# A change to a kernel

A Trainium2 kernel in raw Bass. Each change is traced through the code before it is run; then its result is given, and at the end why.

## The inputs

From the reference program:

~~~python
D_MODEL = 1024
BATCH = 1
SEQ = 512
DEPTH = 2
ATTN_HEADS = 8
HEAD_DIM = 64
ATTN_WIDTH = ATTN_HEADS * HEAD_DIM
DILATED_PATTERNS = ((128, 1), (512, 4), (2048, 16))
REL_BUCKETS = 32
REL_MAX_DISTANCE = 1024
SSD_HEADS = 16
SSD_HEADDIM = 64
SSD_INNER = SSD_HEADS * SSD_HEADDIM
SSD_GROUPS = 2
SSD_STATE = 128
SSD_XBC = SSD_INNER + 2 * SSD_GROUPS * SSD_STATE
SSD_CONV = 7
SSD_CHUNK = 128
SC_WIDTH = 512
SC_CONV = 3
MIX_WIDTH = ATTN_WIDTH + SSD_INNER + SC_WIDTH
N_IN = 3 * ATTN_WIDTH + SSD_INNER + SSD_XBC + 2 * SSD_HEADS + 3 * SC_WIDTH
D_FF = 2816
FFN_CONV = 3
EPS = 1e-6
NEG_INF = -1e30
kernel_name = "hybrid_dilated_ssd_shortconv_encoder"
_drawn_inputs = setup_inputs
def setup_inputs(seed: int = 0) -> dict:
    key = jax.random.key(seed)
    ks = jax.random.split(key, 24)
    nrm = lambda k, shape: jax.random.normal(k, shape, jnp.float32)
    dt0 = jnp.exp(jax.random.uniform(ks[8], (DEPTH, 2, SSD_HEADS), jnp.float32,
                                     math.log(1e-3), math.log(1e-1)))
    return {
        "x": nrm(ks[0], (BATCH, SEQ, D_MODEL)),
        "rel_table": 0.5 * nrm(ks[1], (REL_BUCKETS, ATTN_HEADS)),
        "norm1_g": 1.0 + 0.1 * nrm(ks[2], (DEPTH, D_MODEL)),
        "w_in": nrm(ks[3], (DEPTH, D_MODEL, N_IN)) * D_MODEL ** -0.5,
        "q_norm_g": 1.0 + 0.1 * nrm(ks[4], (DEPTH, HEAD_DIM)),
        "k_norm_g": 1.0 + 0.1 * nrm(ks[5], (DEPTH, HEAD_DIM)),
        "ssd_conv_w": nrm(ks[6], (DEPTH, SSD_CONV, SSD_XBC)) * SSD_CONV ** -0.5,
        "ssd_conv_b": 0.01 * nrm(ks[7], (DEPTH, SSD_XBC)),
        "ssd_dt_bias": dt0 + jnp.log(-jnp.expm1(-dt0)),
        "ssd_a_log": jnp.log(jax.random.uniform(ks[9], (DEPTH, 2, SSD_HEADS), jnp.float32, 1.0, 16.0)),
        "ssd_d": 1.0 + 0.1 * nrm(ks[10], (DEPTH, SSD_HEADS)),
        "ssd_norm_g": 1.0 + 0.1 * nrm(ks[11], (DEPTH, SSD_INNER)),
        "sc_conv_w": nrm(ks[12], (DEPTH, SC_CONV, SC_WIDTH)) * SC_CONV ** -0.5,
        "sc_conv_b": 0.01 * nrm(ks[13], (DEPTH, SC_WIDTH)),
        "w_out": nrm(ks[14], (DEPTH, MIX_WIDTH, D_MODEL)) * MIX_WIDTH ** -0.5,
        "norm2_g": 1.0 + 0.1 * nrm(ks[15], (DEPTH, D_MODEL)),
        "ffn_w_up": nrm(ks[16], (DEPTH, D_MODEL, 2 * D_FF)) * D_MODEL ** -0.5,
        "ffn_conv_w": nrm(ks[17], (DEPTH, FFN_CONV, 2 * D_FF)) * FFN_CONV ** -0.5,
        "ffn_conv_b": 0.01 * nrm(ks[18], (DEPTH, 2 * D_FF)),
        "ffn_w_down": nrm(ks[19], (DEPTH, D_FF, D_MODEL)) * D_FF ** -0.5,
    }
def setup_inputs(seed=0):
    import zlib
    import numpy as np
    out = dict(_drawn_inputs(seed))
    spreads = {}
    factors = {'q_norm_g': 6.744,
     'k_norm_g': 5.996,
     'ssd_conv_b': 3.958,
     'sc_conv_b': 8.0,
     'ffn_conv_b': 6.478}
    for name, (base, spread) in spreads.items():
        noise = np.random.default_rng([zlib.crc32(name.encode()), seed]).standard_normal(out[name].shape)
        drawn = base * np.exp(spread * noise) if base else spread * noise
        out[name] = __import__('jax').numpy.asarray(drawn.astype(out[name].dtype))
    for name, factor in factors.items():
        out[name] = (out[name] * factor).astype(out[name].dtype)
    return out
~~~

## The kernel

This version passes the check below. Parts that the changes do not touch are left out, as marked.

~~~python
import math
from contextlib import ExitStack
import numpy as np
import concourse.bass as bass
from concourse import mybir
F32, F32R = mybir.dt.float32, mybir.dt.float32r
ACT, ALU = mybir.ActivationFunctionType, mybir.AluOpType
P = 128
D_MODEL, SEQ, DEPTH = 1024, 512, 2
HEADS, HEAD_DIM = 8, 64
PATTERNS = ((128, 1), (512, 4), (2048, 16))
BUCKETS, MAX_DISTANCE = 32, 1024
SSD_HEADS, SSD_GROUPS = 16, 2
# ... lines 14 to 20 left out
DOWN_C = -(-FF_T // KT)
# ... lines 22 to 39 left out
XBC_ORDER = (8, 9, 10, 11, 0, 1, 2, 3, 4, 5, 6, 7)
CHUNKS = ([("qk", n) for n in range(8)] + [("dt", 0)] + [("v", j) for j in range(4)] + [("xbc", n) for n in XBC_ORDER]
# ... lines 42 to 44 left out
POS = {c: i for i, c in enumerate(CHUNKS)}
SLOTS = CHUNKS[POS["sc", 0]:POS["o2", 0]]
TILES = ([("qk", n) for n in range(8)] + [("dt", 0)] + [("xbc", n) for n in XBC_ORDER] + [("sc", j) for j in range(12)]
         + [("z", t) for t in range(8)] + [("o1", m) for m in range(8)] + [("o2", h) for h in range(16)] + [("up", j) for j in range(2 * FF_T)] + [("down", m) for m in range(KT)])
def _tile_banks():
    place, used, last = {}, {0: 0, 1: 0, 7: 0}, 1
    for kind, i in TILES:
        if kind in ("xbc", "o2", "up"):
            last = (1, 7, 0)[{"xbc": XBC_ORDER.index(i) if kind == "xbc" else 0, "o2": i, "up": i + 1}[kind] % 3]
        else:
            last = 1 - last % 7
        place[kind, i] = last, used[last]
        used[last] += 1
    return place, used
TILE_BANK, BANK_USES = _tile_banks()
XBC_BANK7 = sum(TILE_BANK["xbc", n][0] == 7 for n in XBC_ORDER)
# ... lines 61 to 66 left out
GROUP_AT = (2, 13)
SEG_AT = {GROUP_AT[h // 8] + h % 8 + (1 if h % 8 < 3 else 2): h for h in range(SSD_HEADS)}
WEIGH_AT = {GROUP_AT[h // 8] + 2 + h % 8: h for h in range(SSD_HEADS)}
PAIR_AT = {GROUP_AT[t // 4] + 4 + 2 * (t % 4): t for t in range(SSD_HEADS // 2)}
# ... lines 71 to 73 left out
        self.handle, self.per, self.now = handle, per, now
    def at(self, k):
        return self.handle, self.now[0] * self.per + k
class Steps:
    def __init__(self, eng, sem):
        self.eng, self.sem, self.n = eng, sem, 0
# ... lines 80 to 83 left out
def build_trunk(nc, a):
# ... lines 85 to 90 left out
        for n, at, shape, dt in parts:
# ... lines 92 to 98 left out
    def sem(name, per=0):
        return Count(ctx.enter_context(nc.semaphore(name)), per, now)
# ... lines 101 to 127 left out
    rm = region("region_m", 107,
# ... lines 129 to 138 left out
                ("e", 74, [P, 2, 2, SEQ], F32), ("mh_sc", 82, [P, 4, SEQ], F32R), ("ml_sc", 90, [P, 4, SEQ], F32R),
# ... lines 140 to 147 left out
    Q, K, XC, BC, V, QKSQ = (rm[n] for n in ("q_raw", "k_raw", "xc", "bc", "v", "qk_sq"))
    PTS, S, PR, BIAS = (rm[n] for n in ("probs_t", "scores", "probs", "bias_t"))
    QHI, QLO, KHI, KLO = (rm[n] for n in ("q_high", "q_low", "k_high", "k_low"))
    XT, SIN, BT, ER, EA, E = (rm[n] for n in ("x_tok", "s_in", "b_tok", "exp_rows", "exp_cs", "e"))
    HEAD_E = (E[:, 0, :, :], E[:, 1, :, :], rm["e_third"][:, :, :], SQ[:, :, :])
    SCC, CX, SCA, SCP, Z = (rm[n] for n in ("sc_c", "sc_cx", "sc_acc", "sc_prod", "z"))
    FHI, FLO, FG, FV, FS, FP = (rm[n] for n in ("ff_hi", "ff_lo", "ff_gate", "ff_val", "ff_silu", "ff_prod"))
    def mixed(part, k):
        if k < 8:
            return rm[f"m{part}_{('at', 'sc')[k // 4]}"][:, k % 4, :]
        return (rh[f"m{part}_ssd0"] if k < 12 else rm[f"m{part}_ssd1"])[:, k % 4, :]
# ... lines 159 to 161 left out
    def bank(i):
        return BANK[:, i, :]
# ... lines 164 to 175 left out
    bias_stored = sem("bias_stored")
    bias_landed = [sem(f"bias_landed{i}", 32) for i in range(4)]
    w_landed = [sem("w_landed0"), sem("w_landed1")]
    w_hi, w_lo, w_used = sem("w_hi", NCH), sem("w_lo", NCH), sem("w_used", NCH)
    evac = {b: sem(f"evac{b}", BANK_USES[b]) for b in BANK_USES}
    dve_step = sem("dve_step")
    sq_done, sq_added, ss_done = sem("sq_done", 16), sem("sq_added", 14), sem("ss_done", 4)
    ln_done, root_done, square_done = sem("ln_done", 4), sem("root_done", 4), sem("square_done", 1)
    n_hi, n_lo = sem("n_hi", 16), sem("n_lo", 16)
    y_sq, y_tree, y_hi, y_lo = sem("y_sq", 8), sem("y_tree", 4), sem("y_hi", 8), sem("y_lo", 8)
    x_part, x_added, o2_first = sem("x_part", 8), sem("x_added", 8), sem("o2_first", 8)
    qk_sq, qk_ss, qk_ln, qk_root, qk_norm = (sem(n, 8) for n in ("qk_sq_done", "qk_ss", "qk_ln", "qk_root", "qk_norm"))
    qk_high, qk_low = sem("qk_high", 8), sem("qk_low", 8)
    dt_row, r_col = sem("dt_row", 1), sem("r_col", 1)
    xbc_scaled, up_scaled, sca_scaled = sem("xbc_scaled", 12), sem("up_scaled", 2 * FF_T), sem("sca_scaled", 4)
    v_copied = sem("v_copied", 4)
    tap_first, tap_done, silu_done = sem("tap_first", 12), sem("tap_done", 12 * 5), sem("silu_done", 3)
    cx_tap, sca_done, sc_hi, sc_lo = sem("cx_tap", 4), sem("sca_done", 8), sem("sc_hi_done", 4), sem("sc_lo_done", 4)
    at_qk, at_neg, at_exp, at_p = (sem(n, UNITS) for n in ("at_qk", "at_neg", "at_exp", "at_p"))
    at_tr, at_ptc = sem("at_tr", UNITS), sem("at_ptc", UNITS)
    at_pv, at_hi, at_lo = sem("at_pv", UNITS), sem("at_hi", 4), sem("at_lo", 4)
    dt_tr, dt_x, dt_e, dt_w, dt_ln, a_exp, dt_done, lndt_done, da_done = (
        sem(n, 1) for n in ("dt_tr", "dt_x", "dt_e", "dt_w", "dt_ln", "a_exp", "dt_done", "lndt_done", "da_done"))
# ... lines 199 to 205 stand in the diff
    z_done = sem("z_done", 2)
    ff_tap, ff_silu, ff_hi, ff_lo = sem("ff_tap", 2 * FF_T), sem("ff_silu_done", FF_T), sem("ff_hi_done", FF_T), sem("ff_lo_done", FF_T)
    def head_e(h):
        return HEAD_E[h % 4]
    def par(col, n=1):
        return PAR[:, now[0], col:col + n]
    def column(d, h):
        return d * DIR + h
    def direction_chunk(j):
        d, i = j % 2, j // 2
        return d, (i if d == 0 else QT - 1 - i)
    block = ctx.enter_context(nc.Block())
    @block.sync
    def _(sp):
        x_rows = a["x_t"].rearrange("(k p) s -> p k s", p=P)
        par_rows = a["params"].rearrange("l p n -> p l n")
        def load_x(i):
            sp.dma_start(X[:, 2 * i:2 * i + 2, :], x_rows[:, 2 * i:2 * i + 2, :]).then_inc(x_landed[i].handle, 16)
        sp.dma_start(PAR[:, :, 0:PA_CONV7], par_rows[:, :, 0:PA_CONV7]).then_inc(gains_landed.handle, 16)
        load_x(0)
        def bias(h):
            rows = bass.AP(scratch.tensor, h * COPIES * REL + P - 1, [[REL - 8, P // 8], [REL - 1, 8], [1, TOEP]])
            sp.dma_start(BIAS[:, h % 4, :], rows)\
# ... lines 229 to 239 left out
        def head_rows(h):
            grp, n = h // 8, h % 8
            if h == 0:
                sp.wait_ge(*rows_stored.at(32))
                sp.wait_ge(*at_pv.at(UNITS))
            if n % 4 == 3:
                sp.wait_ge(*st_mm.at(6 * grp + 6))
            if h >= 4:
                sp.wait_ge(*y_mm.at(2 * ((h - 4) // 2) + 2))
            rows = bass.AP(sum_rows.tensor, h * SEQ, [[0, P], [DIR * SEQ, 2], [1, SEQ]])
            sp.dma_start(head_e(h), rows).then_inc(rows_landed[h % 4].handle, 16)
        def pair_exps(t):
            if t >= 2:
                sp.wait_ge(*y_read.at(t - 1))
            for d in range(2):
                rows = bass.AP(sum_rows.tensor, (2 * DIR + DIR * d + 2 * t) * SEQ + (P, 0)[d], [[SEQ, 2], [0, 64], [1, SEQ - P]])
                sp.dma_start(EA[:, t % 2, d, :], rows).then_inc(ea_landed[t % 2].handle, 16)
        for layer in range(DEPTH):
            now[0] = layer
            for pos, (kind, i) in enumerate(CHUNKS):
                if kind == "dt":
                    g = layer * NCH + pos
                    sp.wait_ge(w_lo.handle, g - 1)
                    sp.dma_start(W[:, g % 2, 0:512].rearrange("p (a n) -> p a n", a=2),
                                 a["w_dt"][2 * layer:2 * layer + 2, :, :].rearrange("a p n -> p a n"))\
                        .then_inc(w_landed[g % 2].handle, 16)
                elif kind in ("o1", "o2"):
                    load(pos, a["w_out"], layer * 2 * KT + OUT_ORDER.index((i, int(kind[1]) - 1)))
                elif kind == "up":
                    load(pos, a["w_up"], layer * 2 * FF_T + i)
                elif kind == "dn":
                    last = i % DOWN_C == DOWN_C - 1
                    load(pos, a["w_down"], layer * DOWN_C * KT + i, (FF_T - (DOWN_C - 1) * KT) * P if last else CHUNK)
                else:
                    first = {"qk": C_QK, "v": C_V, "xbc": C_XBC, "z": C_Z, "sc": C_SC}[kind]
                    load(pos, a["w_in"], layer * C_DT + first + i)
# ... lines 276 to 283 stand in the diff
                    for piece in range(1, 4):
                        load_x(piece)
                    sp.dma_start(CON[:, :, :], a["constants"]).then_inc(con_landed.handle, 16)
                if layer == 0 and (kind, i) == ("qk", 1):
                    sp.dma_start(rm["onehot"][:, :], a["onehot"]).then_inc(setup_landed.handle, 16)
                    sp.dma_start(rm["log_count"][:, :], a["log_count"]).then_inc(setup_landed.handle, 16)
                    sp.dma_start(rm["table"][:, :], a["rel_table"]).then_inc(setup_landed.handle, 16)
                    sp.dma_start(PAR[:, :, PA_CONV7:PA_N], par_rows[:, :, PA_CONV7:PA_N]).then_inc(par_landed.handle, 16)
                if (kind, i) == ("v", 2):
                    if layer == 0:
                        sp.wait_ge(bias_stored.handle, 16)
                    sp.wait_ge(*w_used.at(1))
                    for h in range(4):
                        bias(h)
                for h in range(4, HEADS):
                    if kind == "xbc" and XBC_ORDER.index(i) == 2 + BLOCKS_BEFORE[4 * (h // 2 - 1) - 2] // KT:
                        sp.wait_ge(*at_neg.at(8 * (h // 2 - 1)))
                        bias(h)
        out_rows = a["out_t"].rearrange("(k p) s -> p k s", p=P)
        for m in range(KT):
            b, k = TILE_BANK["down", m]
            sp.wait_ge(*evac[b].at(k + 1))
            sp.dma_start(out_rows[:, m, :], X[:, m, :]).then_inc(x_stored.handle, 16)
        sp.wait_ge(x_stored.handle, 16 * KT)
    @block.gpsimd
    def _(pool):
# ... lines 310 to 324 left out
        def scale_states(n):
# ... lines 326 to 330 left out
            if j >= 2:
                pool.wait_ge(*st_mm.at(n - 1))
            g.tensor_tensor(SQ[:, j % 2, :].rearrange("p (h e) -> p h e", e=64), XT[:, c, :].rearrange("p (h e) -> p h e", e=64),
                            WS[:, c, col:col + 8].unsqueeze(2).to_broadcast([P, 8, 64]), ALU.mult).then_inc(xs_done.handle, 1)
# ... lines 335 to 340 left out
        def gate(t):
            pool.wait_ge(*t_read.at(t + 1))
            pool.wait_ge(*z_done.at(t // 4 + 1))
            g.tensor_tensor(XC[:, t, :], XC[:, t, :], Z[:, t % 4, :], ALU.mult).then_inc(y_comb.handle, 1)
        w_low(0)
        w_low(1)
        for layer in range(DEPTH):
            now[0] = layer
            for pos in range(POS["sc", 0]):
                low_after(*CHUNKS[pos])
                if layer == 0 and CHUNKS[pos] == ("qk", 2):
                    pool.wait_ge(bias_row.handle, 2)
                    g.dma_start(scratch[:, :, :], rm["bias_row"][:, :].unsqueeze(1).to_broadcast([HEADS, COPIES, REL]))\
                        .then_inc(bias_stored.handle, 16)
            for s, (kind, i) in enumerate(SLOTS):
                if kind == "sc" and i % 3 == 2:
                    t = i // 3
                    pool.wait_ge(*sc_hi.at(t + 1))
                    g.tensor_tensor(rm["ml_sc"][:, t, :], SCP[:, :], rm["mh_sc"][:, t, :].bitcast(F32), ALU.subtract)\
                        .then_inc(sc_lo.handle, 1)
                for grp in range(SSD_GROUPS):
                    if 0 <= s - GROUP_AT[grp] < 3:
                        for j in range(2):
                            scale_states(6 * grp + 2 * (s - GROUP_AT[grp]) + j)
                if s in WEIGH_AT:
                    add_directions(WEIGH_AT[s])
                if s in PAIR_AT:
                    add_backward(PAIR_AT[s])
                if s in (16, 17):
                    gate(2 * (s - 16))
                    gate(2 * (s - 16) + 1)
                if s in (20, 21, 22):
                    gate(s - 16)
                if s == 24:
                    gate(7)
                if s == 23:
                    sum_squares(0)
            sum_squares(1)
            for m in range(KT):
                low_after("o2", m)
            for j in range(2 * FF_T):
                low_after("up", j)
                if j % 2 == 1:
                    t = j // 2
                    pool.wait_ge(*ff_hi.at(t + 1))
                    g.tensor_tensor(FLO[:, t, :], FP[:, :], FHI[:, t, :].bitcast(F32), ALU.subtract).then_inc(ff_lo.handle, 1)
            for i in range(DOWN_C * KT):
                low_after("dn", i)
    @block.scalar
    def _(act):
        sc = nc.scalar
        def w_high(n):
            act.wait_ge(w_landed[n % 2].handle, 16 * (n // 2 + 1))
            sc.activation(WHI[:, n % 2, :], W[:, n % 2, :], ACT.Copy).then_inc(w_hi.handle, 1)
        def high_after(kind, i):
            act.wait_ge(*w_used.at(POS[kind, i] + 1))
            n = now[0] * NCH + POS[kind, i] + 2
            if n < DEPTH * NCH:
                w_high(n)
        def norm_high(norm, k):
            sc.activation(HHI[:, k, :], X[:, k, :], ACT.Copy, scale=par((PA_N1, PA_N2)[norm] + k)).then_inc(n_hi.handle, 1)
# ... lines 402 to 407 left out
        def root(name, src, mean_scale):
            n = NORMS.index(name)
            act.wait_ge(*ss_done.at(n + 1))
            dst = (RSTD, RSTD2, rm["rstd_ssd1"][:, :], RSTD)[n]
# ... lines 412 to 419 left out
        def scan_high(t):
            act.wait_ge(*y_comb.at(t + 1))
            sc.activation(mixed("h", 8 + t), XC[:, t, :], ACT.Copy, scale=par(PA_SNG + t)).then_inc(y_hi.handle, 1)
        def qk_root_of(n):
            act.wait_ge(*qk_ss.at(n + 1))
            sc.activation(QKSQ[:, n, :], bank(6 + n % 2), ACT.Ln, bias=EPSC[:, 1 - n // 4:2 - n // 4],
                          scale=1.0 if n < 4 else 1.0 / HEAD_DIM).then_inc(qk_ln.handle, 1)
            act.wait_ge(*qk_ln.at(n + 1))
            sc.activation(QKSQ[:, n, :], QKSQ[:, n, :], ACT.Exp, scale=-0.5).then_inc(qk_root.handle, 1)
        def split_high(n):
            act.wait_ge(*qk_norm.at(n + 1))
            sc.activation((QHI, KHI)[n // 4][:, n % 4, :], (Q, K)[n // 4][:, n % 4, :], ACT.Copy).then_inc(qk_high.handle, 1)
        def centre_tap(i):
            n = XBC_ORDER[i]
            b, _ = TILE_BANK["xbc", n]
            col = PA_CONV7 + 8 * n
            act.wait_ge(*xbc_scaled.at(i + 1))
            sc.activation(conv_tile(n), bank(b), ACT.Identity, bias=par(col + 7), scale=par(col + 3)).then_inc(tap_first.handle, 1)
        def at_soft(u):
            act.wait_ge(*at_neg.at(u + 1))
            if u >= 4:
                act.wait_ge(*at_tr.at(u - 3))
            sc.activation(PR[:, u % 4, :], S[:, u % 2, :], ACT.Exp, bias=NEGMAX[:, u % 4:u % 4 + 1], scale=-1.0,
                          accum_out=DEN[:, u % 4:u % 4 + 1]).then_inc(at_exp.handle, 1)
        def at_evac(u):
            act.wait_ge(*at_tr.at(u + 1))
# ... lines 446 to 451 stand in the diff
        act.wait_ge(eps_done.handle, 2)
        for layer in range(DEPTH):
            now[0] = layer
            sc.preload_act_table_set("natural_log_exp_and_others")
            if layer == 0:
                act.wait_ge(gains_landed.handle, 16)
                for k in range(KT):
                    act.wait_ge(x_landed[k // 2].handle, 16)
                    norm_high(0, k)
                    if k == 1:
                        w_high(0)
                for k in range(KT):
                    first_square(k)
                    if k == 3:
                        w_high(1)
            root("norm1", bank(6), 1.0 / D_MODEL)
            for n in range(8):
                b, k = TILE_BANK["qk", n]
                high_after("qk", n)
                act.wait_ge(*evac[b].at(k + 1))
                sc.activation(QKSQ[:, n, :], (Q, K)[n // 4][:, n % 4, :], ACT.Square).then_inc(qk_sq.handle, 1)
                if n >= 1:
                    qk_root_of(n - 1)
                if n >= 3:
                    split_high(n - 3)
            high_after("dt", 0)
            qk_root_of(7)
            split_high(5)
            high_after("v", 0)
            split_high(6)
            split_high(7)
            high_after("v", 1)
# ... lines 484 to 487 left out
            sc.activation(RCOL[:, :], bank(6).rearrange("p (c n) -> p c n", n=P)[:, :, 64], ACT.Copy).then_inc(r_col.handle, 1)
            act.wait_ge(*dt_w.at(1))
            sc.activation(SM[:, 3, :], SM[:, 2, :], ACT.Ln).then_inc(dt_ln.handle, 1)
            high_after("v", 2)
            act.wait_ge(*dt_done.at(1))
            sc.activation(SM[:, 2, :], SM[:, 2, :], ACT.Ln).then_inc(lndt_done.handle, 1)
            high_after("v", 3)
            act.wait_ge(*r_col.at(1))
            for c in range(QT):
                sc.activation(V[:, c, :], bank(2 + c), ACT.Copy, scale=RCOL[:, c:c + 1]).then_inc(v_copied.handle, 1)
            at_soft(0)
            at_soft(1)
            high_after("xbc", XBC_ORDER[0])
            centre_tap(0)
            for p in range(PAIRS):
                if p:
                    at_evac(2 * p - 2)
                    at_evac(2 * p - 1)
                for n in range(1, 12):
                    if LAST_PAIR[n] == p - 1:
                        centre_tap(n)
                if p + 1 < PAIRS:
                    at_soft(2 * p + 2)
                    at_soft(2 * p + 3)
                for n in range(1, 12):
                    if LAST_PAIR[n] == p:
                        high_after("xbc", XBC_ORDER[n])
                if p and p % 4 == 0:
                    at_out(p // 4 - 1)
            centre_tap(11)
            at_evac(UNITS - 2)
            at_evac(UNITS - 1)
            for s, (kind, i) in enumerate(SLOTS):
                if s in SEG_AT:
# ... lines 522 to 534 stand in the diff
                    sc.activation(T[0:64, 0, :], BANK[0:64, 2, :], ACT.Copy).then_inc(cs_row.handle, 1)
                    sc.activation(ER[0:64, :], BANK[0:64, 2, :], ACT.Exp).then_inc(cs_exp.handle, 1)
                    act.wait_ge(*dec_mm.at(1))
                    sc.activation(EW[:, :, :], bank(4).rearrange("p (c n) -> p c n", n=P), ACT.Exp).then_inc(dec_exp.handle, 1)
                    for b in (0, 1, 7):
                        last = max(k for (kd, _), (bk, k) in TILE_BANK.items() if kd == "xbc" and bk == b)
                        act.wait_ge(*evac[b].at(last + 1))
# ... lines 542 to 547 stand in the diff
                        act.wait_ge(*tok_tr.at(5 * grp + n + 1))
                        dst = BT[:, :, :].rearrange("p c n -> p (c n)") if n == 0 else XT[:, n - 1, :]
                        sc.activation(dst, bank((2, 4, 5, 6, 7)[n]), ACT.Copy).then_inc(tok_copied.handle, 1)
                if kind == "sc" and i % 3 == 1:
                    t = i // 3
                    b, n = TILE_BANK[kind, i]
                    act.wait_ge(*evac[b].at(n + 1))
                    if t:
                        act.wait_ge(*sc_hi.at(t))
                    sc.activation(SCA[:, :], CX[:, :], ACT.Identity, bias=par(PA_SC + 4 * t + 3), scale=par(PA_SC + 4 * t + 1))\
                        .then_inc(cx_tap.handle, 1)
                if 20 <= s < 24:
                    scan_square(s - 20)
                    scan_high(s - 20)
                if s == 25:
                    act.wait_ge(*y_read.at(8))
                    for t in range(4, 7):
                        scan_high(t)
                if s == 26:
                    scan_high(7)
                    root("ssd0", bank(6), 1.0 * SSD_GROUPS / SSD_W)
                    for t in range(4, 7):
                        scan_square(t)
            scan_square(7)
            for m in range(KT):
# ... lines 573 to 577 left out
                high_after("o2", m)
                if m == 0:
                    root("ssd1", bank(6), 1.0 * SSD_GROUPS / SSD_W)
# ... lines 581 to 589 left out
            for j in range(2 * FF_T):
                t, col = j // 2, PA_FF + 4 * j
                b, _ = TILE_BANK["up", j]
                high_after("up", j)
# ... lines 594 to 600 left out
                if j % 2 == 1:
                    b, n = TILE_BANK["up", j - 1]
                    act.wait_ge(*evac[b].at(n + 1))
                    if t:
                        act.wait_ge(*ff_hi.at(t))
                    sc.activation(FS[:, :], FG[:, t % 2, :], ACT.Silu).then_inc(ff_silu.handle, 1)
            for i in range(DOWN_C * KT):
                high_after("dn", i)
                if i % DOWN_C == DOWN_C - 1 and layer + 1 < DEPTH:
                    b, n = TILE_BANK["down", i // DOWN_C]
                    act.wait_ge(*evac[b].at(n + 1))
# ... lines 612 to 616 left out
    def _(dve):
# ... lines 618 to 621 left out
        def setup():
            for r in range(2):
                dve.wait_ge(bias_mm.handle, r + 1)
                v.tensor_tensor(rm["bias_row"][:, 512 * r:512 * r + 512], BANK[0:HEADS, 4 + r, :],
                                rm["log_count"][:, 512 * r:512 * r + 512], ALU.add).then_inc(bias_row.handle, 1)
# ... lines 627 to 652 left out
        def xbc_scale(i):
            b, _ = TILE_BANK["xbc", XBC_ORDER[i]]
            dve.wait_ge(*w_used.at(POS["xbc", XBC_ORDER[i]] + 1))
            v.tensor_tensor(bank(b), bank(b), RSTD, ALU.mult).then_inc(xbc_scaled.handle, 1)
        def tap(i, m):
            n = XBC_ORDER[i]
            b, _ = TILE_BANK["xbc", n]
# ... lines 660 to 669 left out
            if m == 5:
                ins.then_inc(evac[b].handle, 1)
            else:
                ins.then_inc(tap_done.handle, 1)
        def qk_scale(n):
            src = (Q, K)[n // 4][:, n % 4, :]
            dve.wait_ge(*qk_root.at(n + 1))
            dve.wait_ge(*evac[TILE_BANK["qk", n][0]].at(TILE_BANK["qk", n][1] + 1))
# ... lines 678 to 697 left out
        def at_low(t):
            dve.wait_ge(*at_hi.at(t + 1))
            v.tensor_tensor(rm["ml_at"][:, t, :], bank(6), rm["mh_at"][:, t, :].bitcast(F32), ALU.subtract).then_inc(at_lo.handle, 1)
# ... lines 701 to 706 left out
                    at = slice(P * c, P * c + P)
                    ins = v.tensor_scalar(head_e(h)[:, d, at], head_e(h)[:, d, at], AS[:, c, column(d, h):column(d, h) + 1], 80.0,
                                          ALU.subtract, ALU.min)
            ins.then_inc(seg_done.handle, 1)
        def weigh(h):
            dve.wait_ge(*e_done.at(h + 1))
            v.tensor_tensor(head_e(h), head_e(h), CB[:, :, :], ALU.mult).then_inc(g_done.handle, 1)
        def combine(t):
            dve.wait_ge(*y_mm.at(2 * t + 2))
            step(v.scalar_tensor_tensor(XC[:, t, :], XC[:, t, :], par(PA_D + t), bank(6 + t % 2), ALU.mult, ALU.add))
            dve.wait_ge(*yo_mm.at(t + 1))
            dve.wait_ge(*ea_landed[t % 2].at(32 * (t // 2 + 1)))
            spans = (slice(P, SEQ), slice(0, SEQ - P))
            if t:
                dve.wait_ge(*t_read.at(t))
            for d in range(2):
                step(v.tensor_tensor(T[:, d, spans[d]], BANK[:, 4 + d, spans[d]], EA[:, t % 2, d, :], ALU.mult))
            v.tensor_tensor(XC[:, t, spans[0]], XC[:, t, spans[0]], T[:, 0, spans[0]], ALU.add).then_inc(y_read.handle, 1)
        def mask_products(grp):
            dve.wait_ge(*cb_mm.at(grp + 1))
            for d in range(2):
                v.tensor_tensor(chunks(CB[:, d, :]), chunks(bank(6)), con[("le", "ge")[d]].unsqueeze(1).to_broadcast([P, QT, P]),
                                ALU.mult).then_inc(cb_done.handle, 1)
# ... lines 730 to 742 stand in the diff
            v.tensor_tensor(SIN[:, d, i, :], bank(4 + d), T[:, d, :], ALU.add).then_inc(sin_done.handle, 1)
        for layer in range(DEPTH):
            now[0] = layer
            if layer == 0:
                dve.wait_ge(gains_landed.handle, 16)
                for k in range(KT):
                    dve.wait_ge(x_landed[k // 2].handle, 16)
                    norm_low(0, k)
                for k in range(1, KT):
                    first_add(k)
            root_ready("norm1")
            for n in range(8):
                b, _ = TILE_BANK["qk", n]
                dve.wait_ge(*w_used.at(POS["qk", n] + 1))
                v.tensor_tensor((Q, K)[n // 4][:, n % 4, :], bank(b), RSTD, ALU.mult).then_inc(evac[b].handle, 1)
                if n == 0:
                    v.tensor_tensor(RSTD2, RSTD, RSTD, ALU.mult).then_inc(square_done.handle, 1)
                    v.tensor_copy(T[64:128, 0, :], RS[64:128, 0, :]).then_inc(dt_row.handle, 1)
                if n == 0 and layer == 0:
                    setup()
                if n >= 2:
                    qk_scale(n - 2)
                if n >= 4:
                    split_low(n - 4)
            b, _ = TILE_BANK["dt", 0]
            dve.wait_ge(*w_used.at(POS["dt", 0] + 1))
            v.tensor_tensor(T[0:64, 0, :], BANK[0:64, b, :], RS[0:64, 0, :], ALU.mult).then_inc(evac[b].handle, 1)
# ... lines 770 to 808 left out
                    at_neg_max(2 * p + 3)
                for n in range(12):
                    if n == 0 and p == 0 or n and LAST_PAIR[n] == p - 1:
                        for m in range(6):
                            tap(n, m)
                for n in range(1, 12):
                    if LAST_PAIR[n] == p:
                        xbc_scale(n)
            for m in range(6):
                tap(11, m)
            for s, (kind, i) in enumerate(SLOTS):
                if s == 0:
                    at_low(3)
                    dve.wait_ge(*dec_exp.at(1))
                    v.tensor_tensor(WS[:, :, :], EW[:, :, 0:64], DT[:, :, :], ALU.mult).then_inc(ws_done.handle, 1)
                if s == 1:
                    dve.wait_ge(*cs_tr.at(1))
                    dve.wait_ge(*lndt_done.at(1))
                    step(v.tensor_tensor(AS[:, :, :].rearrange("p c n -> p (c n)"), BANK[:, 3, 0:256], SM[:, 2, :], ALU.subtract))
                    dve.sem_inc(cs_col.handle, 1)
                if s in SEG_AT:
                    seg(SEG_AT[s])
                for grp in range(SSD_GROUPS):
# ... lines 832 to 838 stand in the diff
                    dve.wait_ge(*w_used.at(POS[kind, i] + 1))
                    if s == 0:
                        dve.wait_ge(*square_done.at(1))
                    v.tensor_tensor(SCC[:, :], bank(b), RSTD2, ALU.mult).then_inc(evac[b].handle, 1)
                if kind == "sc" and i % 3 == 1:
                    b0, n0 = TILE_BANK[kind, i - 1]
                    dve.wait_ge(*w_used.at(POS[kind, i] + 1))
                    dve.wait_ge(*evac[b0].at(n0 + 1))
                    v.tensor_tensor(CX[:, :], bank(b), SCC[:, :], ALU.mult).then_inc(evac[b].handle, 1)
                if kind == "sc" and i % 3 == 2:
                    t = i // 3
                    dve.wait_ge(*w_used.at(POS[kind, i] + 1))
                    if t:
                        dve.wait_ge(*sc_lo.at(t))
# ... lines 853 to 860 stand in the diff
                if s in WEIGH_AT:
                    weigh(WEIGH_AT[s])
                low_after(kind, i)
                if s in PAIR_AT:
                    combine(PAIR_AT[s])
                if kind == "sc" and i % 3 == 1:
                    t = i // 3
                    dve.wait_ge(*cx_tap.at(t + 1))
                    for tp, o in ((0, -1), (2, 1)):
                        lo, hi = max(0, -o), SEQ - max(0, o)
                        v.scalar_tensor_tensor(SCA[:, lo:hi], CX[:, lo + o:hi + o], par(PA_SC + 4 * t + tp), SCA[:, lo:hi],
                                               ALU.mult, ALU.add).then_inc(sca_done.handle, 1)
                        dve.wait_ge(*sca_done.at(2 * t + 1 + tp // 2))
                if kind == "z":
                    dve.wait_ge(*w_used.at(POS[kind, i] + 1))
                    if i < 4:
                        dve.wait_ge(*sc_lo.at(4))
                    else:
                        dve.wait_ge(*y_comb.at(i - 3))
                    v.tensor_tensor(Z[:, i % 4, :], bank(b), RSTD, ALU.mult).then_inc(evac[b].handle, 1)
                if 20 <= s < 24:
                    scan_low(s - 20)
                if s == 25:
# ... lines 884 to 886 left out
            for m in range(KT):
                b1, n1 = TILE_BANK["o1", m]
                dve.wait_ge(*evac[b1].at(n1 + 1))
                for half in range(2):
                    b, n = TILE_BANK["o2", 2 * m + half]
# ... lines 892 to 895 left out
                    v.tensor_tensor(T[:, half, :], bank(b), (RSTD2, rm['rstd_ssd1'][:, :])[half], ALU.mult).then_inc(evac[b].handle, 1)
                    dve.wait_ge(*evac[b].at(n + 1))
# ... lines 898 to 911 left out
            for j in range(2 * FF_T):
                t, col = j // 2, PA_FF + 4 * j
                b, n = TILE_BANK["up", j]
# ... lines 915 to 919 left out
                v.scalar_tensor_tensor(acc[:, 0:SEQ - 1], BANK[:, b, 1:SEQ], par(col + 2), acc[:, 0:SEQ - 1], ALU.mult, ALU.add)\
                    .then_inc(evac[b].handle, 1)
                if j % 2 == 1:
                    dve.wait_ge(*evac[b].at(n + 1))
# ... lines 924 to 928 left out
            for m in range(KT):
                b, n = TILE_BANK["down", m]
                dve.wait_ge(*w_used.at(POS["dn", DOWN_C * m + DOWN_C - 1] + 1))
                v.tensor_tensor(X[:, m, :], bank(b), X[:, m, :], ALU.add).then_inc(evac[b].handle, 1)
# ... lines 933 to 939 left out
    def _(pe):
        mm, transpose = nc.tensor.matmul, nc.tensor.transpose
        def bias_rows():
            pe.wait_ge(setup_landed.handle, 48)
            for r in range(2):
                mm(BANK[0:HEADS, 4 + r, :], rm["table"][:, :], rm["onehot"][:, 512 * r:512 * r + 512], start=True, stop=True)\
# ... lines 946 to 950 left out
        def tile_bank(kind, i):
            b, k = TILE_BANK[kind, i]
            if now[0] or k:
                pe.wait_ge(*evac[b].at(k))
# ... lines 955 to 958 left out
        def block_of(kind, i, k, width=P):
            s = weights(kind, i) if k == 0 else (now[0] * NCH + POS[kind, i]) % 2
            b = tile_bank(kind, i) if k == 0 else TILE_BANK[kind, i][0]
# ... lines 962 to 965 left out
        def tile(kind, i, width=P):
# ... lines 967 to 978 left out
        def qk_sum(n):
            b, k = TILE_BANK["qk", n]
# ... lines 981 to 1039 left out
        def to_tokens(grp):
            pe.wait_ge(*silu_done.at(2 + grp))
            if grp:
                pe.wait_ge(*y_read.at(4))
                pe.wait_ge(*g_done.at(8))
            else:
                pe.wait_ge(*cs_exp.at(1))
                pe.wait_ge(*cs_row.at(1))
                pe.wait_ge(*dec_exp.at(1))
                pe.wait_ge(*at_lo.at(4))
                pe.wait_ge(*evac[7].at(XBC_BANK7))
            for c in range(QT):
                ins = transpose(BANK[:, 2, P * c:P * c + P], BC[:, grp, P * c:P * c + P], con["ident"])
            ins.then_inc(tok_tr.handle, 1)
            for c in range(QT):
                for m in range(4):
                    ins = transpose(BANK[:, 4 + c, P * m:P * m + P], XC[:, 4 * grp + m, P * c:P * c + P], con["ident"])
                ins.then_inc(tok_tr.handle, 1)
        def chunk_products(grp):
            pe.wait_ge(*tok_copied.at(5 * grp + 5))
            for c in range(QT):
                at = slice(P * c, P * c + P)
                ins = mm(BANK[:, 6, at], BC[:, grp, at], BC[:, 2 + grp, at], start=True, stop=True)
            ins.then_inc(cb_mm.handle, 1)
        def chunk_state(n):
            grp, j = n // 6, n % 6
# ... lines 1066 to 1072 stand in the diff
            if t % 4 == 0:
                pe.wait_ge(*cb_done.at(2 * (t // 4) + 2))
            if t >= 2:
                pe.wait_ge(*y_read.at(t - 1))
            for c in range(QT):
                for h in (2 * t, 2 * t + 1):
                    half = 64 * (h % 2)
                    ins = mm(BANK[half:half + 64, 6 + t % 2, P * c:P * c + P], XT[:, c, 64 * (h % 8):64 * (h % 8) + 64],
                             head_e(h)[:, 0, P * c:P * c + P], start=True, stop=True)
                    if c == QT - 1:
# ... lines 1083 to 1089 stand in the diff
                for d in range(2):
                    c = i + 1 if d == 0 else QT - 2 - i
                    ins = mm(BANK[:, 4 + d, P * c:P * c + P], SIN[:, d, i, at], BC[:, 2 + grp, P * c:P * c + P],
                             start=True, stop=True)
            ins.then_inc(yo_mm.handle, 1)
        def output_first(m):
            s, b = weights("o1", m), tile_bank("o1", m)
            for k in range(KT):
                at = slice(P * k, P * k + P)
                ins = products(bank(b), WHI[:, s, at], WLO[:, s, at], mixed("h", k), mixed("l", k), k == 0, k == KT - 1)
            ins.then_inc(w_used.handle, 1)
        def output_scan(m):
            s = weights("o2", m)
            for grp in range(SSD_GROUPS):
                b = tile_bank("o2", 2 * m + grp)
                for k in range(4):
                    if m == 0:
                        pe.wait_ge(*y_lo.at(4 * grp + k + 1))
                    at = slice(P * (4 * grp + k), P * (4 * grp + k) + P)
                    ins = products(bank(b), WHI[:, s, at], WLO[:, s, at], mixed("h", 8 + 4 * grp + k), mixed("l", 8 + 4 * grp + k),
                                   k == 0, k == 3)
                ins.then_inc((o2_first, w_used)[grp].handle, 1)
        for layer in range(DEPTH):
# ... lines 1113 to 1129 left out
            b, n = TILE_BANK["dt", 0]
            pe.wait_ge(*evac[b].at(n + 1))
# ... lines 1132 to 1159 left out
            for s, (kind, i) in enumerate(SLOTS):
# ... lines 1161 to 1172 left out
                for grp in range(SSD_GROUPS):
                    if s == GROUP_AT[grp]:
                        to_tokens(grp)
                    if s == GROUP_AT[grp] + 1:
                        chunk_products(grp)
                    if 0 <= s - GROUP_AT[grp] - 1 < 3:
                        for j in range(2):
                            chunk_state(6 * grp + 2 * (s - GROUP_AT[grp] - 1) + j)
# ... lines 1181 to 1244 left out
    sc = np.stack([_blocks(m, KT) for m in (wc, wxin, wb)], axis=2).reshape(DEPTH, 12, P, CHUNK)
# ... lines 1246 to 1286 left out
~~~

## The check

Each version is built for the chip and then run in the instruction-level simulator with its race detector on. The run must end, and the outputs must be finite and agree with the reference within bounds. A version can fail by a data race, a semaphore race, a deadlock, NaN or inf, wrong values, a read of memory that it has not written, or a refusal by the build. The simulator fills memory that was never written with NaN and refuses most reads of bytes that still belong to an earlier tile. The race detector takes semaphore waits and drains, with what follows from them, as order. Queue order serves between TensorE's matmuls and transposes, except in the row-tile case below; on another engine it does not order a compute instruction's write after an earlier compute instruction's read, whatever the distance. It also counts as data races, when nothing orders them, two engines on one PSUM bank and 32-partition quadrant, reads included; two matmuls from different row tiles of one tiling mode into one bank and quadrant; and two Pool instructions in which different Q7 cores both read or both write the same 16 partitions, the cores being counted from each operand's start partition. A wait on an engine's compute instruction covers its earlier compute instructions. Most reads of SBUF or PSUM bytes last written under another tensor's name are refused, padding included.

## Change 1, to the kernel above

~~~diff
--- before.py
+++ after.py
@@ -199,7 +199,8 @@
     cs_mm, cs_row, cs_exp, cs_tr, cs_col, dec_mm, dec_exp, ws_done = (
         sem(n, 1) for n in ("cs_mm", "cs_row", "cs_exp", "cs_tr", "cs_col", "dec_mm", "dec_exp", "ws_done"))
     tok_tr, tok_copied = sem("tok_tr", 10), sem("tok_copied", 10)
-    cb_mm, cb_done, xs_done, st_mm, sin_done = sem("cb_mm", 2), sem("cb_done", 4), sem("xs_done", 12), sem("st_mm", 12), sem("sin_done", 12)
+    sin_first = sem("sin_first", 4)
+    cb_mm, cb_done, xs_done, st_mm, sin_done = sem("cb_mm", 2), sem("cb_done", 4), sem("xs_done", 12), sem("st_mm", 12), sem("sin_done", 8)
     seg_done, e_done, g_done, gs_done, y_mm = (
         sem(n, SSD_HEADS) for n in ("seg_done", "e_done", "g_done", "gs_done", "y_mm"))
     yo_mm, y_read, t_read, z_copied, y_comb = (sem(n, 8) for n in ("yo_mm", "y_read", "t_read", "z_copied", "y_comb"))
@@ -276,8 +277,8 @@
                 slot = pos - POS["sc", 0]
                 if slot == 4:
                     store_rows()
-                if slot - 2 in SEG_AT:
-                    head_rows(SEG_AT[slot - 2])
+                if slot - 1 in SEG_AT:
+                    head_rows(SEG_AT[slot - 1])
                 if slot - 1 in PAIR_AT:
                     pair_exps(PAIR_AT[slot - 1])
                 if layer == 0 and (kind, i) == ("qk", 0):
@@ -446,6 +447,12 @@
             if u >= 4:
                 act.wait_ge(*at_pv.at(u - u % 2 - 2))
             sc.activation(PTS[:, u % 4, :, :], bank(4 + u % 2).rearrange("p (j i) -> p j i", i=P), ACT.Copy).then_inc(at_ptc.handle, 1)
+        def gate_silu(last):
+            for i in (last - 1, last):
+                b, n = TILE_BANK["z", i]
+                act.wait_ge(*evac[b].at(n + 1))
+            sc.activation(Z[:, :, :], Z[:, :, :], ACT.Silu).then_inc(z_done.handle, 1)
+            sc.preload_act_table_set("natural_log_exp_and_others")
         def at_out(t):
             act.wait_ge(*at_pv.at(8 * t + 8))
             sc.activation(rm["mh_at"][:, t, :], bank(6), ACT.Copy).then_inc(at_hi.handle, 1)
@@ -522,13 +529,15 @@
                     h = SEG_AT[s]
                     act.wait_ge(*seg_done.at(h + 1))
                     sc.activation(head_e(h), head_e(h), ACT.Exp).then_inc(e_done.handle, 1)
-                if s and SLOTS[s - 1] in (("z", 3), ("z", 7)):
-                    for last in (SLOTS[s - 1][1] - 1, SLOTS[s - 1][1]):
-                        b, n = TILE_BANK["z", last]
-                        act.wait_ge(*evac[b].at(n + 1))
-                    sc.activation(Z[:, :, :], Z[:, :, :], ACT.Silu).then_inc(z_done.handle, 1)
-                    sc.preload_act_table_set("natural_log_exp_and_others")
+                if s and SLOTS[s - 1] == ("z", 3):
+                    gate_silu(3)
                 high_after(kind, i)
+                if s and SLOTS[s - 1] == ("z", 7):
+                    gate_silu(7)
+                if kind == "sc" and i % 3 == 2:
+                    b, n = TILE_BANK[kind, i]
+                    act.wait_ge(*evac[b].at(n + 1))
+                    sc.activation(rm["mh_sc"][:, i // 3, :], SCP[:, :], ACT.Copy).then_inc(sc_hi.handle, 1)
                 if s == 0:
                     at_out(3)
                     act.wait_ge(*cs_mm.at(1))
@@ -542,6 +551,11 @@
                     for part in (BC[:, :, :], XC[:, 0:4, :], XC[:, 4:8, :]):
                         sc.activation(part, part, ACT.Silu).then_inc(silu_done.handle, 1)
                     sc.preload_act_table_set("natural_log_exp_and_others")
+                for grp in range(SSD_GROUPS):
+                    if s == GROUP_AT[grp] + 1:
+                        for d in range(2):
+                            act.wait_ge(*st_mm.at(6 * grp + d + 1))
+                            sc.activation(SIN[:, d, 0, :], bank(4 + d), ACT.Copy).then_inc(sin_first.handle, 1)
                 if s in GROUP_AT:
                     grp = GROUP_AT.index(s)
                     for n in range(5):
@@ -730,13 +744,9 @@
         def state_in(n):
             grp, j = n // 6, n % 6
             (d, c), i = direction_chunk(j), j // 2
-            if i == 0:
-                dve.wait_ge(*st_mm.at(n + 1))
-                v.tensor_copy(SIN[:, d, 0, :], bank(4 + d)).then_inc(sin_done.handle, 1)
-                return
             dve.wait_ge(*(t_read.at(4) if grp else rows_stored.at(32)))
             col = 64 + column(d, 8 * grp)
-            dve.wait_ge(*sin_done.at(n - 1))
+            dve.wait_ge(*(sin_first.at(2 * grp + j - 1) if j < 4 else sin_done.at(4 * grp + j - 3)))
             step(v.tensor_tensor(T[:, d, :].rearrange("p (h e) -> p h e", e=64), SIN[:, d, i - 1, :].rearrange("p (h e) -> p h e", e=64),
                                  EW[:, c, col:col + 8].unsqueeze(2).to_broadcast([P, 8, 64]), ALU.mult))
             dve.wait_ge(*st_mm.at(n + 1))
@@ -832,7 +842,7 @@
                     if s == GROUP_AT[grp] + 1:
                         mask_products(grp)
                     if 0 <= s - GROUP_AT[grp] - 1 < 3:
-                        for j in range(2):
+                        for j in range(2 * (s > GROUP_AT[grp] + 1)):
                             state_in(6 * grp + 2 * (s - GROUP_AT[grp] - 1) + j)
                 b, n = TILE_BANK[kind, i]
                 if kind == "sc" and i % 3 == 0:
@@ -853,8 +863,6 @@
                     v.tensor_tensor(bank(b), bank(b), RSTD, ALU.mult).then_inc(sca_scaled.handle, 1)
                     dve.wait_ge(*sca_scaled.at(t + 1))
                     v.tensor_tensor(SCP[:, :], bank(b), SCA[:, :], ALU.mult).then_inc(evac[b].handle, 1)
-                    dve.wait_ge(*evac[b].at(n + 1))
-                    v.tensor_copy(rm["mh_sc"][:, t, :], SCP[:, :]).then_inc(sc_hi.handle, 1)
                 if kind == "o1":
                     dve.wait_ge(*w_used.at(POS[kind, i] + 1))
                     v.tensor_tensor(X[:, i, :], bank(b), X[:, i, :], ALU.add).then_inc(evac[b].handle, 1)
@@ -1066,7 +1074,7 @@
             d, c = direction_chunk(j)
             pe.wait_ge(*xs_done.at(n + 1))
             if j >= 2:
-                pe.wait_ge(*sin_done.at(n - 1))
+                pe.wait_ge(*(sin_first.at(2 * grp + j - 1) if j < 4 else sin_done.at(4 * grp + j - 3)))
             mm(bank(4 + d), BT[:, c, :], SQ[:, j % 2, :], start=True, stop=True).then_inc(st_mm.handle, 1)
         def within(t):
             pe.wait_ge(*gs_done.at(2 * t + 2))
@@ -1083,7 +1091,8 @@
                         ins.then_inc(y_mm.handle, 1)
         def from_states(t):
             grp, at = t // 4, slice(P * (t % 4), P * (t % 4) + P)
-            pe.wait_ge(*sin_done.at(6 * grp + 6))
+            pe.wait_ge(*sin_first.at(2 * grp + 2))
+            pe.wait_ge(*sin_done.at(4 * grp + 4))
             if t:
                 pe.wait_ge(*y_read.at(t))
             for i in range(QT - 1):
~~~

### Trace

1. Hunks in order.
 - Semaphores: adds `sin_first` (4 per layer); `sin_done` falls from 12 to 8 per layer.
 - SP: `head_rows` moves from `slot - 2` to `slot - 1`. It touches E, `e_third`, SQ and `rows_landed`.
 - ACT helper: `gate_silu(last)` on Z with `evac` and `z_done`.
 - ACT slots: z 3 silu stays before `high_after`, z 7 silu goes after it. The `mh_sc` copy now runs on ACT and increments `sc_hi`.
 - ACT slots: copies bank 4+d into `SIN[:, d, 0, :]` at s = 3 and 14 and increments `sin_first`.
 - DVE `state_in`: the i == 0 branch is gone and one wait is renumbered. The loop is empty at the first slot of each group.
 - DVE slots: a self wait on `evac` and the `mh_sc` copy are removed.
 - PE: `chunk_state` and `from_states` waits are renumbered.

2. Do the `sin` counts fit? In group 0, ACT increments `sin_first` to 1 (d=0) and 2 (d=1). `range(2 * (s > GROUP_AT[grp] + 1))` is empty at s=3. At s=4 it gives n=2,3 and at s=5 n=4,5, so `sin_done` reaches 4. Group 1 adds 2 and 4. The layer totals are 4 and 8, equal to the declared sizes, so layer 1 offsets are exact.

3. `state_in` and `chunk_state` waits, tried by number. j=2 waits `sin_first.at(2*grp+1)`, which is the d=0 copy, and j=3 waits +2, the d=1 copy. j=4 waits `sin_done.at(4*grp+1)`, raised by j=2, and j=5 waits +2, raised by j=3. In `chunk_state`, bank 4 is rewritten by j=2 only after ACT read it, and by j=4 only after DVE read it. In `state_in`, `SIN[:, d, i-1]` is read only after its writer. The first state of group 1 is n=6: j=0 has no such wait, but banks 4 and 5 were last read by ACT's token copies, and `chunk_products` waited `tok_copied.at(10)`.

4. May `from_states` read a missing SIN entry? It waits for `sin_first` 2*grp+2 and `sin_done` 4*grp+4. These are two counters from two engines, each at its group's final value, so all six entries exist.

5. Is the new ACT write of `SIN[:, d, 0]` ordered after old readers in group 1? ACT waits `st_mm.at(7)`. PE issued `from_states(3)` at s=12, before that matmul, and a wait on PE covers its earlier instructions. DVE's group 0 reads of entry 0 precede `y_read(4)`, which PE waited for in `to_tokens(1)`. For group 0, `to_tokens(0)` waits `at_lo.at(4)`, `evac[7]`, `cs_exp` and `dec_exp`, so attention users and DVE's taps are behind `st_mm`. The region map around SIN is left out, so an alias touched by DVE at s=1 to 3 cannot be checked.

6. Bank conflicts and operands. ACT reads bank 4 or 5 after the matmul that filled it. PE's next write to that bank waits `sin_first`, and DVE's read waits the later `st_mm`. `mask_products` reads bank 6. ScalarE may read PSUM and write SBUF, so both copies are legal. Copy with fp32 input and an F32R output already occurs for `mh_at`.

7. T in `state_in`: do the missing j=0,1 calls remove protection? Those calls never touched T. The j=2 call still waits `rows_stored` or `t_read.at(4)`. j=4 rewrites T[:,0] after `sin_done` of j=2, the instruction that read it. That order is closed.

8. The `mh_sc` move. DVE writes SCP with an `evac[b]` increment, and ACT waits `evac[b].at(n + 1)` with the same tile's b and n, then copies. Pool waits `sc_hi.at(t+1)` and reads SCP and `mh_sc`; DVE's SCP write reaches it through ACT's wait. DVE's next SCP write waits `sc_lo.at(t)`, which follows the ACT copy. By waiting on DVE's latest instruction, ACT inherits what DVE knew about the old bytes at 82 to 90 KiB.

9. Which orders used the removed DVE wait or the DVE `sc_hi`? ACT rewrites SCA at i%3==1 after `sc_hi.at(t)`. That is now its own increment, made after `evac` of the SCP product that read SCA, so the order remains. DVE's SCC rewrite follows its `cx_tap` wait, which is behind the CX product. DVE's CX rewrite follows the `sca_done` waits. Z's first writes wait `sc_lo.at(4)`, behind all four SCP reads and products.

10. Deadlock at s=2, 5, 8 and 11, where ACT now waits for DVE's SCP. At s=2, DVE needs only `w_used`, taps and `sca_scaled`; ACT's `cx_tap` came at s=1. At s=5, DVE first runs `state_in(4)` and `state_in(5)`, needing `st_mm` 5 and 6. These need `xs_done` 5 and 6, which Pool issues at s=4, before it waits `sc_hi.at(2)`. They also need `sin_done` from s=4. At s=8 and 11, DVE runs only `seg(4)` and `seg(7)` before the product; `weigh` and `combine` come later. No cycle appears.

11. Deadlock at s=3: ACT does exp of head 0, `high_after`, then waits `st_mm` 1 and 2. PE needs `tok_copied` (ACT s=2) and `xs_done` (Pool s=2). DVE's `seg(0)` needs SP's slot 4, which is now earlier than before. At s=14 the same holds with `y_read(4)` from s=12 and `g_done(8)` from s=11. PE's left-out slot lines are not seen.

12. `head_rows` one slot earlier: can SP block on work that needs later loads? Head 3 goes at slot 8 and needs `st_mm(6)`, s=5. Head 4 goes at slot 9 and needs `y_mm(2)`, s=6. Head 6 goes at 11 and needs s=8. Head 11 goes at 19 and needs `st_mm(12)`, s=16, and `y_mm(8)`, s=12. Head 15 goes at 23 and needs `y_mm(12)`, s=19, and `st_mm(12)`. The margins are three slots or more. Head 0 at slot 4 comes after `store_rows()` in the same slot, so `rows_stored` can be met.

13. Does the earlier DMA overwrite live rows? Heads from 4 on wait for `y_mm` of the pair holding h-4, which follows seg, exp, weigh and the Pool sum. SQ also waits for every `st_mm` of its group. Heads 0 to 2 rely on `at_pv.at(UNITS)` and `rows_stored`; the place of `e_third` is left out, which leaves a small doubt.

14. `gate_silu(7)` after `high_after`: the chunk order is left out, but z 4 waits `y_comb(1)` from `gate(0)` at s=16, and `gate(4)` is at s=20, which fits z 7 at slot 19. Then ACT at s=20 waits for PE's tile 20, which needs weights split at s=18 and an `evac` from earlier slots, not `z_done(2)`. ACT releases head 13's exp before it, so Pool's `add_directions(13)` is not held. The Silu still follows `evac` of z 6 and z 7, and the log/exp set is preloaded again. Copy belongs to every set, per the Trainium skill on ScalarE activation LUTs, so the splits are safe around it.

15. Weighing: no fault was found. The riskiest new access is ACT's write of `SIN[:, d, 0, :]` from bank 4+d. `act.wait_ge(*st_mm.at(6 * grp + d + 1))` closes it before, and the `sin_first` waits in `chunk_state`, `state_in` and `from_states` close it after. Residual risk is an unseen alias of SIN or `e_third`. The forecast is that the version passes.

Verdict before the run: it passes the check (chance of passing: 84 in 100).

### Result

The version passed the check. It also gave the right result on a Trainium2 chip.

## Why change 1 passed

A near version failed with a semaphore race:

~~~text
SemaphoreRace: DVE (I-4314) increments semaphore 200:sin_done from 2 to 3 and is not ordered after PE (I-8316)'s wait for it >= 2, which can be met by Activation (I-1951) (incremented it to 2) and also by this update: on hardware the wait may pass after either.
~~~

From that version to this one (the hunks that bear on the fault; 4 others are left out):

~~~diff
--- before.py
+++ after.py
@@ -200,5 +200,6 @@
         sem(n, 1) for n in ("cs_mm", "cs_row", "cs_exp", "cs_tr", "cs_col", "dec_mm", "dec_exp", "ws_done"))
     tok_tr, tok_copied = sem("tok_tr", 10), sem("tok_copied", 10)
-    cb_mm, cb_done, xs_done, st_mm, sin_done = sem("cb_mm", 2), sem("cb_done", 4), sem("xs_done", 12), sem("st_mm", 12), sem("sin_done", 12)
+    sin_first = sem("sin_first", 4)
+    cb_mm, cb_done, xs_done, st_mm, sin_done = sem("cb_mm", 2), sem("cb_done", 4), sem("xs_done", 12), sem("st_mm", 12), sem("sin_done", 8)
     seg_done, e_done, g_done, gs_done, y_mm = (
         sem(n, SSD_HEADS) for n in ("seg_done", "e_done", "g_done", "gs_done", "y_mm"))
@@ -551,5 +556,5 @@
                         for d in range(2):
                             act.wait_ge(*st_mm.at(6 * grp + d + 1))
-                            sc.activation(SIN[:, d, 0, :], bank(4 + d), ACT.Copy).then_inc(sin_done.handle, 1)
+                            sc.activation(SIN[:, d, 0, :], bank(4 + d), ACT.Copy).then_inc(sin_first.handle, 1)
                 if s in GROUP_AT:
                     grp = GROUP_AT.index(s)
@@ -740,9 +745,7 @@
             grp, j = n // 6, n % 6
             (d, c), i = direction_chunk(j), j // 2
-            if i == 0:
-                return
             dve.wait_ge(*(t_read.at(4) if grp else rows_stored.at(32)))
             col = 64 + column(d, 8 * grp)
-            dve.wait_ge(*sin_done.at(n - 1))
+            dve.wait_ge(*(sin_first.at(2 * grp + j - 1) if j < 4 else sin_done.at(4 * grp + j - 3)))
             step(v.tensor_tensor(T[:, d, :].rearrange("p (h e) -> p h e", e=64), SIN[:, d, i - 1, :].rearrange("p (h e) -> p h e", e=64),
                                  EW[:, c, col:col + 8].unsqueeze(2).to_broadcast([P, 8, 64]), ALU.mult))
@@ -1072,5 +1075,5 @@
             pe.wait_ge(*xs_done.at(n + 1))
             if j >= 2:
-                pe.wait_ge(*sin_done.at(n - 1))
+                pe.wait_ge(*(sin_first.at(2 * grp + j - 1) if j < 4 else sin_done.at(4 * grp + j - 3)))
             mm(bank(4 + d), BT[:, c, :], SQ[:, j % 2, :], start=True, stop=True).then_inc(st_mm.handle, 1)
         def within(t):
@@ -1089,5 +1092,6 @@
         def from_states(t):
             grp, at = t // 4, slice(P * (t % 4), P * (t % 4) + P)
-            pe.wait_ge(*sin_done.at(6 * grp + 6))
+            pe.wait_ge(*sin_first.at(2 * grp + 2))
+            pe.wait_ge(*sin_done.at(4 * grp + 4))
             if t:
                 pe.wait_ge(*y_read.at(t))
~~~

The risky place is PE's wait in `chunk_state` before it overwrites bank 4 or 5. In the near version ACT's copies into `SIN[:, d, 0, :]` and DVE's later states both raised `sin_done`. For n=3, PE waits `sin_done.at(n - 1)`, a value of 2, meant to show that ACT has copied bank 5. But DVE's n=2 state needs only `rows_stored`, a `sin_done` count of 1 and `st_mm` 3. It could raise the count from 1 to 2 while ACT's second copy was still pending, and PE could then overwrite bank 5 early.

The message names this shape: PE's wait for >= 2, met by Activation or by DVE's update. The message gives no n, but among PE's waits on `sin_done` only n=3 in group 0 of layer 0 asks for 2.

Here each counter has one incrementing engine. `sin_first.at(2 * grp + j - 1)` gives 2 for j=3 in group 0, which only ACT's d=1 copy can supply. For j=4 and 5, `sin_done.at(4 * grp + j - 3)` gives 1 and 2, supplied in order by DVE. `from_states` waits for both finals, `2 * grp + 2` and `4 * grp + 4`. The deciding rule, that a wait must not be met by a different unordered increment, comes from the message. This version's right result on the chip is reported; the near version on a chip is not run.

The trace in hindsight. The forecast was right. Steps 3 and 4 decided it: they match each renumbered wait to its producer, with ACT alone on `sin_first` and DVE alone on `sin_done`. The trace never asked whether a shared counter could be met by the other engine, so the reason for the split was only partly reached. Step 10 is false in "At s=5, DVE first runs `state_in(4)`": `SEG_AT[5]` is 2, so `seg(2)` comes first. Steps 5, 11, 12 and 14 place work in slots whose PE lines or chunk order are left out, and step 6 takes the dtype of `mh_at` from left-out lines. The pass settles the doubts about aliases of SIN and `e_third` for the checker.

To carry over. When part of a counted sequence moves to another engine, check for every wait value whether the other engine's next increment could supply it while the intended one is pending; where it could, separate counters for the two engines, as here, cure it, and so does ordering that increment after the wait or after the intended one.
